# A change to a kernel

A Trainium2 kernel in raw Bass for eight cores. Each change is traced through the code before it is run; then its result is given, and at the end why.

## The inputs

From the reference program:

~~~python
D_MODEL = 1024
BATCH = 8
SEQ = 2048
DEPTH = 1
DEC_BATCH = 32
DEC_SEQ = 16
PAST_LEN = 1024
CHUNK = 64
HEAD_DIM = 64
N_Q_HEADS = (D_MODEL // 2) // HEAD_DIM
N_KV_HEADS = 2
GQA_GROUP = N_Q_HEADS // N_KV_HEADS
WINDOW = 128
WIN_CHUNKS = WINDOW // CHUNK
ATTN_WIDTH = N_Q_HEADS * HEAD_DIM
KV_WIDTH = N_KV_HEADS * HEAD_DIM
POOL_WINDOWS = (2, 4, 8, 16)
N_POOL_GROUPS = len(POOL_WINDOWS)
POOL_WIDTH = D_MODEL // 2
POOL_GROUP_WIDTH = POOL_WIDTH // N_POOL_GROUPS
POOL_PAD = max(POOL_WINDOWS) - 1
MIX_WIDTH = ATTN_WIDTH + POOL_WIDTH
IN_WIDTH = ATTN_WIDTH + 2 * KV_WIDTH + POOL_WIDTH
D_FF = ((8 * D_MODEL + 3 * 256 - 1) // (3 * 256)) * 256
PLE_DIM = 256
N_BUCKETS = 32
MAX_DISTANCE = 128
RMS_EPS = 1e-6
MASK_VALUE = -1e30
def setup_inputs(seed: int = 0) -> dict:
    key = jax.random.key(seed)
    ks = jax.random.split(key, 24)
    nrm = lambda k, shape, s=1.0: jax.random.normal(k, shape, jnp.float32) * s
    win_rows = min(WINDOW, PAST_LEN)
    return {
        "x_prompt": nrm(ks[0], (BATCH, SEQ, D_MODEL)),
        "x_sample": nrm(ks[1], (DEC_BATCH, DEC_SEQ, D_MODEL)),
        "cache_k": nrm(ks[2], (DEPTH, DEC_BATCH, win_rows, N_KV_HEADS, HEAD_DIM)),
        "cache_v": nrm(ks[3], (DEPTH, DEC_BATCH, win_rows, N_KV_HEADS, HEAD_DIM)),
        "state_pool": nrm(ks[4], (DEPTH, DEC_BATCH, POOL_PAD, POOL_WIDTH)),
        "p_prompt": nrm(ks[5], (DEPTH, BATCH, SEQ, PLE_DIM)),
        "p_sample": nrm(ks[6], (DEPTH, DEC_BATCH, DEC_SEQ, PLE_DIM)),
        "rel_bias_table": nrm(ks[7], (N_BUCKETS, N_Q_HEADS), 0.5),
        "g_mix_pre": 1.0 + nrm(ks[8], (DEPTH, D_MODEL), 0.05),
        "w_in": nrm(ks[9], (DEPTH, D_MODEL, IN_WIDTH), D_MODEL ** -0.5),
        "attn_sinks": nrm(ks[10], (DEPTH, N_Q_HEADS), 0.5),
        "w_pool": nrm(ks[11], (DEPTH, N_POOL_GROUPS, POOL_GROUP_WIDTH, POOL_GROUP_WIDTH), POOL_GROUP_WIDTH ** -0.5),
        "pool_scale": 1.0 + nrm(ks[12], (DEPTH, POOL_WIDTH), 0.05),
        "w_out": nrm(ks[13], (DEPTH, MIX_WIDTH, D_MODEL), MIX_WIDTH ** -0.5),
        "g_mix_post": 1.0 + nrm(ks[14], (DEPTH, D_MODEL), 0.05),
        "g_ffn_pre": 1.0 + nrm(ks[15], (DEPTH, D_MODEL), 0.05),
        "w_ffn_gate": nrm(ks[16], (DEPTH, D_MODEL, D_FF), D_MODEL ** -0.5),
        "w_ffn_up": nrm(ks[17], (DEPTH, D_MODEL, D_FF), D_MODEL ** -0.5),
        "w_ffn_down": nrm(ks[18], (DEPTH, D_FF, D_MODEL), D_FF ** -0.5),
        "g_ffn_post": 1.0 + nrm(ks[19], (DEPTH, D_MODEL), 0.05),
        "w_ple": nrm(ks[20], (DEPTH, PLE_DIM, D_MODEL), PLE_DIM ** -0.5),
        "w_ple_gate": nrm(ks[21], (DEPTH, D_MODEL, D_MODEL), D_MODEL ** -0.5),
    }
~~~

## The kernel

This version passes the check below. Parts that the changes do not touch are left out, as marked.

~~~python
import contextlib
import itertools
import math
import numpy as np
import concourse.bass as bass
import concourse.mybir as mybir
from concourse.bass_utils import run_bass_kernel_spmd
F32 = mybir.dt.float32
BF16 = mybir.dt.bfloat16
AF = mybir.ActivationFunctionType
ALU = mybir.AluOpType
AX = mybir.AxisListType
# ... lines 13 to 16 left out
DFF = 2816
NFC = DFF // 128
# ... lines 19 to 56 left out
        self.done = [()] * 8
        self.place = {}
    def take(self, key, bank, *done):
        before = self.done[bank]
        self.uses[bank] += 1
        self.done[bank] = done
        self.place[key] = (bank, self.uses[bank])
        return before
    def bank(self, key):
        return self.place[key][0]
    def filled(self, key):
        return self.place[key][1]
def numbered(keys):
    return {k: n + 1 for n, k in enumerate(keys)}
def build_program():
# ... lines 72 to 79 left out
    table = din("table", (32, 8))
# ... lines 81 to 86 left out
    c_onehot = din("c_onehot", (32, 256)); c_ident = din("c_ident", (128, 128))
# ... lines 88 to 93 left out
    place = {"at": 16512}
    END = 229344
    def sb(name, shape, dtype):
        size = math.prod(shape[1:]) * (4 if dtype == F32 else 2)
        t = nc.alloc_sbuf_tensor_at(name, list(shape), dtype, offset=place["at"])
        place["at"] += (size + 31) // 32 * 32
        assert place["at"] <= END, (name, place["at"])
        return t
    BLK = (4, 4, 4, 4, 6)
    wg = [sb("wg%d" % i, [128, 8, 512], BF16) for i in range(4)]
    wu = [sb("wu%d" % i, [128, 8, 512], BF16) for i in range(4)]
# ... lines 105 to 113 left out
    wA = sb("wA", [128, 8, 1280], BF16)
    hT0_at = place["at"]
    hT = [sb("hT0", [128, 8, 256], BF16), sb("hT1", [128, 8, 320], BF16)]
    uT = sb("uT", [128, 4, 272], F32)
    winA = sb("winA", [128, 4, 272], F32)
    winB = sb("winB", [128, 4, 272], F32)
    uTs = sb("uTs", [128, 16, 32], F32)
    dT = sb("dT", [128, 4, 320], BF16)
    kT_at = place["at"]
    kT = sb("kT", [128, 2048], BF16)
    qT = [sb("qT%d" % i, [128, 4, 4, 64], BF16) for i in range(2)]
    V = sb("V", [128, 8, 192], BF16)
    qs = sb("qs", [128, 4, 4, 16], BF16)
    ksT = sb("ksT", [128, 4, 144], BF16)
# ... lines 128 to 134 left out
    Pn = [sb("Pn%d" % i, [128, 4, 256], BF16) for i in range(2)]
    PnT0 = sb("PnT0", [128, 512], BF16)
    PnT1 = sb("PnT1", [128, 512], BF16)
    attn_end = place["at"]
# ... lines 139 to 145 left out
    tmp_at = place["at"]
# ... lines 147 to 152 left out
    tb32 = sb("tb32", [128, 8], F32)
    oh = sb("oh", [128, 256], F32)
# ... lines 155 to 163 left out
    junk_mp = [nc.alloc_sbuf_tensor_at("junk_mp%d" % i, [128, 512], BF16, offset=tmp_at + 1024 * i) for i in range(2)]
    wplf = nc.alloc_sbuf_tensor_at("wplf", [128, 4, 128], F32, offset=Sb1_at)
# ... lines 166 to 194 stand in the diff
    PF = [PQ[i // 2][:, (i % 2) * 512:(i % 2 + 1) * 512] for i in range(8)]
    S4 = PQ[0].rearrange("p (b c) -> p b c", b=2)[:, :, 0:386].rearrange("p b (a t) -> p b a t", a=2)
    w_in_v = w_in.rearrange("(k p) c -> p k c", p=128)
    wgv = w_gate.rearrange("(k p) c -> p k c", p=128)
    wuv = w_up.rearrange("(k p) c -> p k c", p=128)
# ... lines 200 to 206 left out
    def slot_len(s):
        return 320 if s == 7 else 256
    NITEM = 36
    LAG = 2
    STEPS = 36 + LAG + 3
    GROUPS = ((0, 1, 2), (3, 4, 5), (6, 7, 8), (9, 10, 11), (12, 13), (14, 15, 16))
    GN = [sum(rows_of(t) for t in g) for g in GROUPS]
# ... lines 214 to 217 left out
    def first_col(a):
# ... lines 219 to 238 stand in the diff
    N_exp = numbered((a, k) for a in range(NITEM) for k in range(4 if a < 32 else 1))
# ... lines 240 to 242 left out
    def act_done(g, c):
        return NFC * g + c + 1
    with contextlib.ExitStack() as stack:
        def sem(name):
            return stack.enter_context(nc.semaphore(name))
# ... lines 248 to 251 left out
        ld_wA = [sem("ld_wA%d" % i) for i in range(2)]
        ld_wpl = sem("ld_wpl"); ld_wo = sem("ld_wo"); ld_wpg = sem("ld_wpg"); ld_wpe = sem("ld_wpe")
        ld_wg = [sem("ld_wg%d" % i) for i in range(5)]
        ld_wu = [sem("ld_wu%d" % i) for i in range(5)]
        ld_wd = [sem("ld_wd%d" % i) for i in range(3)]
# ... lines 257 to 269 left out
        g_rs = {k: sem("g_rs_" + k) for k in KINDS}
        d_hT = {"n1": sem("d_h1"), "n2": sem("d_h2")}
        d_pn = sem("d_pn"); d_x1 = sem("d_x1"); g_hb = sem("g_hb"); d_hb = sem("d_hb"); a_hb = sem("a_hb")
        a_qk = sem("a_qk"); d_u = sem("d_u"); a_v = sem("a_v"); a_ck = sem("a_ck"); d_us = sem("d_us"); d_stg = sem("d_stg")
# ... lines 274 to 280 stand in the diff
        block = stack.enter_context(nc.Block())
        def tensor(pe):
            def norm_transposes(kind, t, bank):
                n = t if kind == "n1" else 17 + t
                rows = rows_of(t)
                for s, v in P.take((kind, t), bank, (d_hT[kind], t + 1)):
                    pe.wait_ge(s, v)
                pe.wait_ge(*hb_done(n))
# ... lines 289 to 307 stand in the diff
                for s, v in P.take(("v", t), bank, (a_v, t + 1)):
                    pe.wait_ge(s, v)
                if t == 0:
                    pe.wait_ge(ld_wA[1], 16)
                a, b_ = slot_cols(t)
                h = hT[slot_of(t) % 2]
                if t < 16:
                    for k in range(8):
                        m = pe.matmul(PF[bank][:, 0:128], h[:, k, a:b_], wA[:, k, 640:768], start=(k == 0), stop=(k == 7))
                else:
                    for b in range(4):
                        for k in range(8):
                            m = pe.matmul(PF[bank][0:16, b * 128:(b + 1) * 128], h[:, k, a + 16 * b:a + 16 * b + 16], wA[:, k, 640:768],
                                          start=(k == 0), stop=(k == 7))
                m.then_inc(full[bank], 1)
# ... lines 323 to 418 left out
            def w_out_rows(t):
# ... lines 420 to 425 left out
                for hf in range(2):
                    bank = next(ring)
                    for sm, v in P.take(("mp", t, hf), bank, (d_x1, 2 * t + hf + 1)):
                        pe.wait_ge(sm, v)
                    for j in range(8):
                        src = aT[s % 2] if j < 4 else plT[s % 2]
                        m = pe.matmul(PF[bank][0:b_ - a, :], src[:, j % 4, a:b_], wo[:, j, hf * 512:(hf + 1) * 512], start=(j == 0), stop=(j == 7))
# ... lines 433 to 444 stand in the diff
                for k in range(8):
                    m = pe.matmul(PF[gbank][:, 0:n], wg[blk][:, k, cc:cc + 128], hT2[:, k, 0:n], start=(k == 0), stop=(k == 7))
                m.then_inc(full[gbank], 1)
# ... lines 448 to 454 left out
            def down(g, j):
# ... lines 456 to 458 left out
                for hf in range(2):
                    for s, v in P.take(("fp", t, hf), bank + hf, (d_x2, t + 1)):
                        pe.wait_ge(s, v)
# ... lines 462 to 469 stand in the diff
            def ple_transposes(t):
# ... lines 471 to 509 left out
            pe.wait_ge(ld_tab, 32)
            pe.matmul(PF[bank][0:8, 0:256], tb32[0:32, :], oh[0:32, :], start=True, stop=True).then_inc(full[bank], 1)
# ... lines 512 to 525 stand in the diff
                for s, v in P.take(("bias", pi), bank, (d_bias, pi // 2 + 1)):
# ... lines 527 to 535 left out
            for n in range(STEPS):
# ... lines 537 to 562 stand in the diff
                    last_rows(n - 28)
                if 0 <= n - LAG < NITEM:
                    p_times_v(n - LAG)
                if n in WO_AT and WO_AT[n] == 16:
# ... lines 567 to 573 stand in the diff
                    if c % 5 == 3 and c // 5 < len(before):
                        ple_rows(before[c // 5])
                after = GROUPS[g + 1] if g < 5 else ()
# ... lines 577 to 589 left out
        def scalar(act):
            def full_of(key):
                act.wait_ge(full[P.bank(key)], P.filled(key))
            def row_squares(kind, t):
                rows = rows_of(t)
                n = t if kind == "n1" else 17 + t
                c = stat(kind, t)
                if kind == "n1":
                    src = xn[t % 3]
                    act.wait_ge(ld_xn[t % 3], 16 * (t // 3 + 1))
                else:
                    src = xn[0]
                    act.wait_ge(ld_x1, 16 * (t + 1))
                if n > 1:
                    full_of(("n1", n - 2) if n - 2 < 17 else ("n2", n - 19))
                act.activation(out=hb[n % 2][0:rows, :], in_=src[0:rows, :], func=AF.Square, scale=1.0 / 32.0,
                               accum_out=stats[0:rows, c:c + 1]).then_inc(a_sq[kind], 1)
            def norm_rows(kind, t):
                rows = rows_of(t)
                n = t if kind == "n1" else 17 + t
                c = stat(kind, t)
                src = xn[t % 3] if kind == "n1" else xn[0]
                act.wait_ge(g_rs[kind], t + 1)
                act.activation(out=hb[n % 2][0:rows, :], in_=src[0:rows, :], func=AF.Copy, scale=stats[0:rows, c + 4:c + 5]).then_inc(a_hb, 1)
            def mix_squares(t):
# ... lines 615 to 618 left out
                for hf in range(2):
                    key = ("mp", t, hf)
                    full_of(key)
                    if t > 0:
# ... lines 623 to 642 stand in the diff
                if t < 16:
                    if t == 0:
                        act.wait_ge(d_clear, 1)
                    if t >= 8:
                        full_of(("O", 2 * t - 13))
                    act.activation(out=V[:, t % 8, :].rearrange("p (a c) -> p a c", c=64)[:, 0:3:2, :],
                                   in_=PF[b][:, 0:128].rearrange("p (a c) -> p a c", c=64), func=AF.Copy).then_inc(a_v, 1)
                else:
                    act.activation(out=Vsn[0:16, :, :], in_=PF[b][0:16, :].rearrange("p (b c) -> p b c", b=4), func=AF.Copy).then_inc(a_v, 1)
# ... lines 652 to 658 left out
            def exps(a):
# ... lines 660 to 662 left out
                for pi in range(4 if a < 32 else 1):
                    act.activation(out=Sb[a % 2][:, pi, 0:1 + nk], in_=Sb[a % 2][:, pi, 0:1 + nk], func=AF.Exp, bias=stats[:, c0 + pi:c0 + pi + 1],
                                   scale=1.0, accum_out=stats[:, c0 + 4 + pi:c0 + 5 + pi]).then_inc(a_P, 1)
            def p_copy(a):
                if has_past(a):
                    full_of(("T", a))
                    n = 512 if a < 32 else 128
                    act.activation(out=PnT0[:, 0:n], in_=PSB[2][:, 0:n], func=AF.Copy).then_inc(a_pt, 1)
            def o_copy(a):
# ... lines 672 to 677 stand in the diff
                full_of(key)
                if g + c > 0:
                    act.wait_ge(d_act, act_done(g, c) - 1)
                act.activation(out=sg[:, 0:GN[g]], in_=PF[b][:, 0:GN[g]], func=AF.Silu).then_inc(a_sg, 1)
# ... lines 682 to 706 left out
            def ple_tanh(t):
# ... lines 708 to 711 left out
# ... lines 712 to 717 stand in the diff
            act.dma_start(out=sel[0:8, :, :], in_=c_sel.rearrange("h (k p) -> h k p", k=5)).then_inc(ld_sink, 16)
# ... lines 719 to 735 stand in the diff
                    pool_copy(i - 1)
                if n == 5:
                    full_of(("ck",))
# ... lines 739 to 767 stand in the diff
                    if c % 5 == 1 and c // 5 < len(before):
                        ple_copy(before[c // 5])
                    if c % 5 == 3 and c // 5 < len(before):
                        ple_tanh(before[c // 5])
                    if c in (15, 18) and after:
                        row_squares("n2", after[(c - 15) // 3])
                if len(after) > 2:
                    row_squares("n2", after[2])
                for t in GROUPS[g]:
# ... lines 777 to 789 left out
        def vector(dve):
            def full_of(key):
                dve.wait_ge(full[P.bank(key)], P.filled(key))
            def norm_cols(kind, t):
                rows = rows_of(t)
                key = (kind, t)
                full_of(key)
                if kind == "n1":
                    a, b_ = slot_cols(t)
# ... lines 799 to 805 stand in the diff
                    b_ = a + rows
                    dst = hT2
# ... lines 808 to 811 left out
            def first_rows(t):
                dve.wait_ge(g_rs["n1"], t + 1)
                if t > 1:
                    full_of(("n1", t - 2))
                c = stat("n1", t)
                dve.tensor_scalar(out=hb[t % 2][:], in0=xn[t % 3][:], scalar1=stats[:, c + 4:c + 5], scalar2=None, op0=ALU.mult).then_inc(d_hb, 1)
# ... lines 818 to 825 left out
            def mix_residual(t):
                rows = rows_of(t)
                c = stat("mp", t)
                dve.wait_ge(g_rs["mp"], t + 1)
                dve.wait_ge(ld_xr[t % 2], 16 * (t // 2 + 1))
                for hf in range(2):
                    hs = slice(hf * 512, (hf + 1) * 512)
# ... lines 833 to 845 stand in the diff
# ... lines 846 to 897 left out
            def state_rows(j):
                for (pi, c1, c2) in ((0, 0, 512), (1, 512, 768)):
                    key = ("stg", j, pi)
# ... lines 901 to 906 stand in the diff
                dve.wait_ge(a_sg, act_done(g, c))
                full_of(uk)
# ... lines 909 to 942 left out
            for i in (0, 2):
                full_of(("gcol", i))
# ... lines 945 to 959 stand in the diff
# ... lines 960 to 965 left out
            for n in range(STEPS):
                i, cc = n // 4, n % 4
                if 0 <= n - 1 < NITEM:
                    reciprocals(n - 1)
                if n < NITEM:
# ... lines 971 to 982 stand in the diff
# ... lines 983 to 985 left out
                if i < 8 and cc in (1, 2):
                    for w in WINDOWS[i]:
                        window_diff(w, 2 * (cc - 1))
                        window_diff(w, 2 * (cc - 1) + 1)
# ... lines 990 to 1006 stand in the diff
# ... lines 1007 to 1021 left out
        def gpsimd(pool):
            def full_of(key):
                pool.wait_ge(full[P.bank(key)], P.filled(key))
# ... lines 1025 to 1038 left out
            def load_gate_up(blk):
                c0, n = 512 * blk, 128 * BLK[blk]
# ... lines 1041 to 1047 stand in the diff
                L, per = (256, 1) if p == 0 else (16, 4)
                a, b = (winA[:], winB[:]) if p == 0 else (winS[0][:], winS[1][:])
# ... lines 1050 to 1059 stand in the diff
                    pool.wait_ge(g_step, N_step[w, k - 1])
                pool.tensor_tensor(out=dst[:, g0:, 2 * step:16 + L], in0=src[:, g0:, 2 * step:16 + L], in1=src[:, g0:, step:16 + L - step],
                                   op=ALU.add).then_inc(g_step, 1)
            def normalise(a):
                nk = keys_of(a)[1]
                c0 = stat("at", a)
# ... lines 1066 to 1074 left out
            def norm_rows(kind, t):
                rows = rows_of(t)
                n = t if kind == "n1" else 17 + t
                c = stat(kind, t)
                src = xn[t % 3] if kind == "n1" else xn[0]
                rstd(kind, t)
                pool.wait_ge(g_rs[kind], t + 1)
                if n > 1:
                    full_of(("n1", n - 2) if n - 2 < 17 else ("n2", n - 19))
                pool.tensor_tensor(out=hb[n % 2][0:rows, :], in0=src[0:rows, :], in1=stats[0:rows, c + 4:c + 5].to_broadcast([rows, 1024]),
                                   op=ALU.mult).then_inc(g_hb, 1)
# ... lines 1086 to 1100 left out
            for n in range(STEPS):
                i, cc = n // 4, n % 4
# ... lines 1103 to 1106 left out
                if i < 8 and cc < 2:
# ... lines 1108 to 1129 stand in the diff
            load_down(2)
            pool.wait_ge(st_x1[1], 16 * 8)
            pool.dma_start(out=wpg[:], in_=w_pg.rearrange("(k p) c -> p k c", p=128)).then_inc(ld_wpg, 16)
            pool.dma_start(out=wpe[:], in_=w_ple.rearrange("(k p) c -> p k c", p=128)).then_inc(ld_wpe, 16)
# ... lines 1134 to 1147 left out
        def sync(sp):
            def xn_load(t):
                if t >= 3:
                    sp.wait_ge(*hb_done(t - 3))
                src = x_p[t * 128:(t + 1) * 128, :] if t < 16 else x_s[:, :]
                sp.dma_start(out=xn[t % 3][0:rows_of(t), :], in_=src).then_inc(ld_xn[t % 3], 16)
# ... lines 1154 to 1158 left out
            def x1_store(t):
# ... lines 1160 to 1166 stand in the diff
                if t >= 3:
# ... lines 1168 to 1170 left out
            def y_store(t):
                sp.wait_ge(d_y, t + 1)
                dst = y_p[t * 128:(t + 1) * 128, :] if t < 16 else y_s[:, :]
                sp.dma_start(out=dst, in_=xs2[t % 3][0:rows_of(t), :]).then_inc(st_y[t % 3], 16)
# ... lines 1175 to 1182 stand in the diff
            sp.wait_ge(d_rsb, 1)
            sp.dma_start(out=rb_dram[:, :], in_=rsb[0:8, :]).then_inc(st_rb, 16)
            xn_load(3)
            sp.wait_ge(st_rb, 16)
# ... lines 1187 to 1208 stand in the diff
# ... lines 1209 to 1258 left out
    ck, cv, sp = f(cache_k)[0], f(cache_v)[0], f(state_pool)[0]
# ... lines 1260 to 1284 left out
~~~

## The check

Each version is built for the chip and then run in the instruction-level simulator with its race detector on. The run must end, and the outputs must be finite and agree with the reference within bounds. A version can fail by a data race, a semaphore race, a deadlock, NaN or inf, wrong values, a read of memory that it has not written, or a refusal by the build. The simulator fills memory that was never written with NaN and refuses most reads of bytes that still belong to an earlier tile. The race detector takes semaphore waits and drains, with what follows from them, as order. Queue order serves between TensorE's matmuls and transposes, except in the row-tile case below; on another engine it does not order a compute instruction's write after an earlier compute instruction's read, whatever the distance. It also counts as data races, when nothing orders them, two engines on one PSUM bank and 32-partition quadrant, reads included; two matmuls from different row tiles of one tiling mode into one bank and quadrant; and two Pool instructions in which different Q7 cores both read or both write the same 16 partitions, the cores being counted from each operand's start partition. A wait on an engine's compute instruction covers its earlier compute instructions. Most reads of SBUF or PSUM bytes last written under another tensor's name are refused, padding included.

## Change 1, to the kernel above

~~~diff
--- before.py
+++ after.py
@@ -166,29 +166,29 @@
     winS = [nc.alloc_sbuf_tensor_at("winS%d" % i, [128, 16, 32], F32, offset=hT0_at + 2048 * i) for i in range(2)]
     place["at"] = zone
     actT = sb("actT", [128, NFC, 384], BF16)
-    hT2 = sb("hT2", [128, 8, 384], BF16)
-    wd_a = sb("wd_a", [128, 10, 1024], BF16)
     wg.append(sb("wg4", [128, 8, 768], BF16))
     wu.append(sb("wu4", [128, 8, 768], BF16))
-    wd_b = sb("wd_b", [128, 4, 1024], BF16)
-    pT = [sb("pT%d" % i, [128, 2, 128], BF16) for i in range(2)]
+    wd_a = sb("wd_a", [128, 6, 1024], BF16)
+    wd_b = sb("wd_b", [128, 8, 1024], BF16)
     pbf = [sb("pbf%d" % i, [128, 256], BF16) for i in range(2)]
-    assert place["at"] <= attn_end
-    place["at"] = attn_end
     wd_c = sb("wd_c", [128, 8, 1024], BF16)
-    wpg = sb("wpg", [128, 8, 1024], BF16)
-    wpe = sb("wpe", [128, 2, 1024], BF16)
     x2b_at = place["at"]
     x2b = sb("x2b", [128, 1024], BF16)
     x2T = sb("x2T", [128, 8, 128], BF16)
+    assert place["at"] <= tmp_at + 2048
+    hT2 = nc.alloc_sbuf_tensor_at("hT2", [128, 8, 384], BF16, offset=tmp_at + 2048)
+    place["at"] = tmp_at + 8192
+    wpg = sb("wpg", [128, 8, 1024], BF16)
+    wpe = sb("wpe", [128, 2, 1024], BF16)
     sg = sb("sg", [128, 384], F32)
+    pT = [sb("pT%d" % i, [128, 2, 128], BF16) for i in range(2)]
     sig_x2 = nc.alloc_sbuf_tensor_at("sig_x2", [128, 1024], F32, offset=x2b_at)
     sig_hb = nc.alloc_sbuf_tensor_at("sig_hb", [128, 1024], F32, offset=hb_at)
     xs2 = [xn[1], xn[2], xr0]
     def sig(t):
         return sig_x2 if t < 14 else sig_hb
     def wd(c):
-        return wd_a[:, c, :] if c < 10 else wd_b[:, c - 10, :] if c < 14 else wd_c[:, c - 14, :]
+        return wd_a[:, c, :] if c < 6 else wd_b[:, c - 6, :] if c < 14 else wd_c[:, c - 14, :]
     PSQ = [nc.alloc_psum_tensor("PS%d" % i, [128, 2048], BF16) for i in range(4)]
     PQ = [PSQ[i][:].bitcast(F32) for i in range(4)]
     PSB = [PSQ[i // 2][:, (i % 2) * 1024:(i % 2 + 1) * 1024] for i in range(8)]
@@ -219,20 +219,35 @@
         return 0 if a >= 32 else 128 if a < 2 else 64 * (a % 2)
     def has_past(a):
         return a >= 2
-    N1_AT = {4 * (t // 2 - 2) + 2 + t % 2: t for t in range(4, 14)}
-    N1_AT.update({21: 14, 22: 15, 23: 16})
+    SQ1_AT, HB1_AT, TR1_AT = {}, {}, {}
+    for t in range(4, 14):
+        n0 = 4 * (t // 2 - 2)
+        SQ1_AT[max(n0 - 1, 0) if t % 2 == 0 else n0 + 2] = t
+        HB1_AT[n0 + 1 + 2 * (t % 2)] = t
+        TR1_AT[n0 + 2 + 2 * (t % 2)] = t
+    SQ1_AT.update({19: 14, 21: 15, 22: 16})
+    HB1_AT.update({20: 14, 22: 15, 23: 16})
+    TR1_AT.update({21: 14, 23: 15, 24: 16})
+    SQ2_AT, HB2_AT, TR2_AT = {24: 0, 26: 1, 28: 2}, {25: 0, 27: 1, 29: 2}, {26: 0, 28: 1, 30: 2}
     WO_AT = {4 * (t // 2 + 1) + 2 + 2 * (t % 2): t for t in range(16)}
     WO_AT[35 + LAG + 1] = 16
-    N2_AT = {30: 0, 32: 1, 34: 2}
     FP_BANK = {t: (0, 4)[j] if len(g) == 2 else (0, 2, 0)[j] if g[0] == 14 else (0, 2, 4)[j] for g in GROUPS for j, t in enumerate(g)}
+    GU_AT = {30: ((), (0,)), 31: ((1,), (2,)), 32: ((), (3,)), 33: ((4,), (5,)), 34: ((), (6,)), 35: ((7,), (8,)),
+             36: ((9,), ()), 37: ((10,), (11,)), 38: ((12,), (13,)), 39: ((14,), (15,))}
+    EARLY = 16
+    ZG = [((4, 0), (1, 2), (3,), (5, 6), (7, 8)) if s < 7 else tuple((oc,) for oc in (4, 0, 1, 2, 3, 5, 6, 7, 8)) for s in range(8)]
+    def z_of(s, *ocs):
+        return [z for z in ZG[s] if z[0] in ocs]
+    def z_key(s, oc):
+        return ("z", s, [z for z in ZG[s] if oc in z][0])
     def stat(kind, n):
         base, ring_n, width = {"n1": (0, 4, 8), "mp": (32, 4, 8), "at": (64, 4, 16), "n2": (128, 4, 8), "fp": (160, 4, 8)}[kind]
         return base + width * (n % ring_n)
     HALF = 255
     P = PsumCounts()
     ring = itertools.cycle((3, 4, 5, 6, 7))
-    N_qk = numbered((s, oc, p) for s in range(8) for oc in ((4, 0, 1, 2, 3)) for p in range(2 if s == 7 else 1))
-    N_u = numbered((s, oc, p) for s in range(8) for oc in (5, 6, 7, 8) for p in range(2 if s == 7 else 1))
+    N_qk = numbered((s, oc, p) for s in range(8) for oc in ((4, 0, 1, 3) if s < 7 else (4, 0, 1, 2, 3)) for p in range(2 if s == 7 else 1))
+    N_u = numbered((s, z[0], p) for s in range(8) for z in z_of(s, 5, 6, 7, 8) for p in range(2 if s == 7 else 1))
     N_t0 = numbered(a for a in range(NITEM) if has_past(a))
     PL = [((0, 1), (2, 3)) if s < 7 else ((0,), (1,), (2,), (3,)) for s in range(8)]
     N_pl = numbered((s, gs) for s in range(8) for gs in PL[s])
@@ -274,7 +289,7 @@
         g_step = sem("g_step"); d_fix = sem("d_fix"); d_dm = sem("d_dm"); d_dt = sem("d_dt"); d_uc = sem("d_uc"); a_pl = sem("a_pl")
         d_sk = sem("d_sk"); d_S = sem("d_S"); d_m = sem("d_m"); a_P = sem("a_P"); d_r = sem("d_r"); g_Pn = sem("g_Pn")
         a_pt = sem("a_pt"); d_pt = sem("d_pt"); a_o = sem("a_o")
-        a_sg = sem("a_sg"); d_act = sem("d_act"); d_fp = sem("d_fp"); d_x2 = sem("d_x2")
+        a_sg = sem("a_sg"); d_sg = sem("d_sg"); d_act = sem("d_act"); d_fp = sem("d_fp"); d_x2 = sem("d_x2")
         a_x2b = sem("a_x2b"); a_x2T = sem("a_x2T"); d_pT = sem("d_pT"); a_sig = sem("a_sig"); d_t3 = sem("d_t3"); d_y = sem("d_y")
         def hb_done(n):
             return (d_hb, n + 1) if n < 4 else (a_hb, n - 3) if n < 20 else (g_hb, n - 19)
@@ -289,19 +304,20 @@
                 for k in range(8):
                     m = pe.transpose(PSB[bank][:, k * 128:k * 128 + rows], hb[n % 2][0:rows, k * 128:(k + 1) * 128], ident[0:rows, 0:rows])
                 m.then_inc(full[bank], 1)
-            def proj(s, oc):
+            def proj(s, z):
                 n = slot_len(s)
                 bank = next(ring)
                 last = 1 if s == 7 else 0
-                done = (a_qk, N_qk[s, oc, last]) if oc < 5 else (d_u, N_u[s, oc, last])
-                for sm, v in P.take(("z", s, oc), bank, done):
+                done = (a_qk, N_qk[s, z[-1] if s == 7 or z != (1, 2) else 1, last]) if z[0] < 5 else (d_u, N_u[s, z[0], last])
+                for sm, v in P.take(("z", s, z), bank, done):
                     pe.wait_ge(sm, v)
                 pe.wait_ge(d_hT["n1"], 17 if s == 7 else 2 * s + 2)
                 if s == 0:
-                    pe.wait_ge(ld_wA[0 if oc < 5 else 1], 16)
-                wc = (oc if oc < 5 else oc + 1) * 128
-                for k in range(8):
-                    m = pe.matmul(PF[bank][:, 0:n], wA[:, k, wc:wc + 128], hT[s % 2][:, k, 0:n], start=(k == 0), stop=(k == 7))
+                    pe.wait_ge(ld_wA[0 if z[0] < 5 else 1], 16)
+                for j, oc in enumerate(z):
+                    wc = (oc if oc < 5 else oc + 1) * 128
+                    for k in range(8):
+                        m = pe.matmul(PF[bank][:, j * n:(j + 1) * n], wA[:, k, wc:wc + 128], hT[s % 2][:, k, 0:n], start=(k == 0), stop=(k == 7))
                 m.then_inc(full[bank], 1)
             def v_rows(t):
                 bank = next(ring)
@@ -433,12 +449,15 @@
                     m.then_inc(full[bank], 1)
             def gate_up(g, c):
                 n = GN[g]
-                gbank, ubank = (0, 1) if c % 2 == 0 else (2, 3)
+                if g == 0 and c < EARLY:
+                    gbank, ubank = next(ring), next(ring)
+                else:
+                    gbank, ubank = (0, 1) if c % 2 == 0 else (2, 3)
                 blk = min(c // 4, 4)
                 cc = (c - 4 * blk) * 128
                 if c == 0:
                     pe.wait_ge(d_hT["n2"], GROUPS[g][-1] + 1)
-                for s, v in P.take(("g", g, c), gbank, (a_sg, act_done(g, c))):
+                for s, v in P.take(("g", g, c), gbank, (d_sg, c + 1) if g == 0 and c < EARLY else (a_sg, act_done(g, c))):
                     pe.wait_ge(s, v)
                 if g == 0 and cc == 0:
                     pe.wait_ge(ld_wg[blk], 16)
@@ -462,8 +481,8 @@
                     for c in range(NFC):
                         if j == 0 and hf == 0:
                             pe.wait_ge(d_act, act_done(g, c))
-                            if g == 0 and c in (0, 10, 14):
-                                pe.wait_ge(ld_wd[(0, 10, 14).index(c)], 16)
+                            if g == 0 and c in (0, 6, 14):
+                                pe.wait_ge(ld_wd[(0, 6, 14).index(c)], 16)
                         m = pe.matmul(PF[bank + hf][0:rows, :], actT[:, c, j * 128:j * 128 + rows], wd(c)[:, hf * 512:(hf + 1) * 512],
                                       start=(c == 0), stop=(c == NFC - 1))
                     m.then_inc(full[bank + hf], 1)
@@ -512,14 +531,8 @@
             pe.wait_ge(d_ident, 1)
             norm_transposes("n1", 0, next(ring))
             norm_transposes("n1", 1, next(ring))
-            for oc in (4, 0, 1, 2, 3):
-                proj(0, oc)
-            norm_transposes("n1", 2, next(ring))
-            norm_transposes("n1", 3, next(ring))
-            v_rows(0)
-            v_rows(1)
-            for oc in (5, 6, 7, 8):
-                proj(0, oc)
+            for z in z_of(0, 4, 1, 3):
+                proj(0, z)
             pe.wait_ge(ld_j2, 16); pe.wait_ge(ld_hk, 48)
             for pi in (0, 2):
                 bank = next(ring)
@@ -537,26 +550,37 @@
                 i, cc = n // 4, n % 4
                 if n < NITEM:
                     scores(n)
-                if n - 1 in N1_AT:
-                    norm_transposes("n1", N1_AT[n - 1], next(ring))
-                if n - 1 in N2_AT:
-                    norm_transposes("n2", N2_AT[n - 1], next(ring))
+                if n == 0:
+                    norm_transposes("n1", 2, next(ring))
+                    norm_transposes("n1", 3, next(ring))
+                    v_rows(0)
+                    v_rows(1)
+                    for z in z_of(0, 5, 7):
+                        proj(0, z)
                 if i < 7:
-                    for oc in ((), (4, 0), (3,), (5, 6))[cc]:
-                        proj(i + 1, oc)
+                    for z in z_of(i + 1, *((), (4, 0), (3,), (5, 6))[cc]):
+                        proj(i + 1, z)
+                for c in GU_AT.get(n, ((), ()))[0]:
+                    gate_up(0, c)
                 if 0 <= n - LAG < NITEM:
                     p_transposes(n - LAG)
                 if 1 <= i < 9 and cc == 0:
                     pool_map(i - 1)
+                if n in TR1_AT:
+                    norm_transposes("n1", TR1_AT[n], next(ring))
+                if n in TR2_AT:
+                    norm_transposes("n2", TR2_AT[n], next(ring))
                 if n == 5:
                     sample_caches()
                 if n in WO_AT and WO_AT[n] < 16:
                     w_out_rows(WO_AT[n])
                 if i < 7:
-                    for oc in ((), (1, 2), (), (7, 8))[cc]:
-                        proj(i + 1, oc)
+                    for z in z_of(i + 1, *((), (1, 2), (), (7, 8))[cc]):
+                        proj(i + 1, z)
                     if cc in (1, 3):
                         v_rows(2 * i + 2 + cc // 2)
+                for c in GU_AT.get(n, ((), ()))[1]:
+                    gate_up(0, c)
                 if n == 27:
                     v_rows(16)
                 if n in (28, 29):
@@ -567,7 +591,7 @@
                     w_out_rows(16)
             for g in range(6):
                 before = GROUPS[g - 1] if g > 0 else ()
-                for c in range(NFC):
+                for c in range(EARLY if g == 0 else 0, NFC):
                     gate_up(g, c)
                     if c % 5 == 1 and c // 5 < len(before):
                         ple_transposes(before[c // 5])
@@ -623,20 +647,27 @@
                         act.wait_ge(a_sq["mp"], 2 * t + hf - 1)
                     act.activation(out=junk_mp[hf][0:rows, :], in_=PF[P.bank(key)][0:rows, :], func=AF.Square, scale=1.0 / 32.0,
                                    accum_out=stats[0:rows, c + hf:c + hf + 1]).then_inc(a_sq["mp"], 1)
-            def qk_copy(s, oc):
-                key = ("z", s, oc)
+            def qk_copy(s, z):
+                key = ("z", s, z)
                 b = P.bank(key)
+                n = slot_len(s)
                 full_of(key)
-                if oc < 4:
-                    act.activation(out=qT[s % 2][:, :, oc, :], in_=PF[b][:, 0:256].rearrange("p (c q) -> p c q", q=64), func=AF.Copy,
-                                   scale=0.125).then_inc(a_qk, 1)
-                    if s == 7:
-                        act.activation(out=qs[:, :, oc, :], in_=PF[b][:, 256:320].rearrange("p (c q) -> p c q", q=16), func=AF.Copy,
+                if z == (1, 2):
+                    act.activation(out=qT[s % 2][:, :, 1:3, :].rearrange("p c j q -> p j c q"), in_=PF[b][:, 0:512].rearrange("p (j c q) -> p j c q", j=2, q=64),
+                                   func=AF.Copy, scale=0.125).then_inc(a_qk, 1)
+                    return
+                for j, oc in enumerate(z):
+                    zs = PF[b][:, j * n:(j + 1) * n]
+                    if oc < 4:
+                        act.activation(out=qT[s % 2][:, :, oc, :], in_=zs[:, 0:256].rearrange("p (c q) -> p c q", q=64), func=AF.Copy,
                                        scale=0.125).then_inc(a_qk, 1)
-                else:
-                    act.activation(out=kT[:, s * 256:(s + 1) * 256], in_=PF[b][:, 0:256], func=AF.Copy).then_inc(a_qk, 1)
-                    if s == 7:
-                        act.activation(out=ksT[:, :, 128:144], in_=PF[b][:, 256:320].rearrange("p (b t) -> p b t", t=16), func=AF.Copy).then_inc(a_qk, 1)
+                        if s == 7:
+                            act.activation(out=qs[:, :, oc, :], in_=zs[:, 256:320].rearrange("p (c q) -> p c q", q=16), func=AF.Copy,
+                                           scale=0.125).then_inc(a_qk, 1)
+                    else:
+                        act.activation(out=kT[:, s * 256:(s + 1) * 256], in_=zs[:, 0:256], func=AF.Copy).then_inc(a_qk, 1)
+                        if s == 7:
+                            act.activation(out=ksT[:, :, 128:144], in_=zs[:, 256:320].rearrange("p (b t) -> p b t", t=16), func=AF.Copy).then_inc(a_qk, 1)
             def v_copy(t):
                 full_of(("v", t))
                 b = P.bank(("v", t))
@@ -672,6 +703,12 @@
                 full_of(("O", a))
                 s, col, nq = (a // 4, (a % 4) * 64, 64) if a < 32 else (7, 256 + 16 * (a - 32), 16)
                 act.activation(out=aT[s % 2][:, :, col:col + nq], in_=PF[2][:, 0:4 * nq].rearrange("p (j q) -> p j q", j=4), func=AF.Copy).then_inc(a_o, 1)
+            def half_tanh(c):
+                key = ("g", 0, c)
+                full_of(key)
+                if c > 0:
+                    act.wait_ge(d_act, c)
+                act.activation(out=sg[:, 0:GN[0]], in_=PF[P.bank(key)][:, 0:GN[0]], func=AF.Tanh, scale=0.5).then_inc(a_sg, 1)
             def silu(g, c):
                 key = ("g", g, c)
                 b = P.bank(key)
@@ -712,6 +749,8 @@
                 if t > 14:
                     act.wait_ge(d_t3, t)
                 act.activation(out=sig(t)[0:rows, :], in_=PQ[2][0:rows, :], func=AF.Tanh, scale=0.5).then_inc(a_sig, 1)
+            act.dma_start(out=tb32[0:32, :], in_=table[:, :]).then_inc(ld_tab, 16)
+            act.dma_start(out=oh[0:32, :], in_=c_onehot[:, :]).then_inc(ld_tab, 16)
             for j, gsrc in enumerate((g_mix_pre, g_ffn_pre)):
                 act.dma_start(out=gtmp2[j][0:8, :], in_=bass.AP(tensor=gsrc.tensor, offset=0, ap=[[128, 8], [1, 128]])).then_inc(ld_gcol[j], 16)
             act.dma_start(out=snk[0:8, :], in_=bass.AP(tensor=sinks.tensor, offset=0, ap=[[1, 8], [1, 1]])).then_inc(ld_sink, 16)
@@ -719,17 +758,17 @@
             act.dma_start(out=j2[:], in_=c_j2.rearrange("p (k q) -> p k q", k=2)).then_inc(ld_j2, 16)
             for t in range(4):
                 row_squares("n1", t)
-            for oc in (4, 0, 1, 2, 3):
-                qk_copy(0, oc)
-            v_copy(0)
-            v_copy(1)
+            for z in z_of(0, 4, 1, 3):
+                qk_copy(0, z)
             for n in range(STEPS):
                 i, cc = n // 4, n % 4
                 if 0 <= n - LAG - 1 < NITEM:
                     o_copy(n - LAG - 1)
                 if i < 7:
-                    for oc in ((), (4, 0), (3,), ())[cc]:
-                        qk_copy(i + 1, oc)
+                    for z in z_of(i + 1, *((), (4, 0), (3,), ())[cc]):
+                        qk_copy(i + 1, z)
+                for c in GU_AT.get(n, ((), ()))[0]:
+                    half_tanh(c)
                 if 0 <= n - LAG < NITEM:
                     p_copy(n - LAG)
                 if 1 <= i < 9 and cc == 0:
@@ -739,29 +778,34 @@
                     act.activation(out=ksT[:, :, 0:128], in_=PSB[P.bank(("ck",))][:, 0:512].rearrange("p (b t) -> p b t", b=4), func=AF.Copy).then_inc(a_ck, 1)
                 if n < NITEM:
                     exps(n)
+                if n == 0:
+                    v_copy(0)
+                    v_copy(1)
                 if i < 7 and cc == 1:
-                    qk_copy(i + 1, 1)
-                    qk_copy(i + 1, 2)
+                    for z in z_of(i + 1, 1, 2):
+                        qk_copy(i + 1, z)
+                if n in HB1_AT:
+                    norm_rows("n1", HB1_AT[n])
+                if n in HB2_AT:
+                    norm_rows("n2", HB2_AT[n])
                 if n in WO_AT and WO_AT[n] < 16:
                     mix_squares(WO_AT[n])
                 if i < 7 and cc in (1, 3):
                     v_copy(2 * i + 2 + cc // 2)
                 if n == 27:
                     v_copy(16)
-                if n in N1_AT:
-                    norm_rows("n1", N1_AT[n])
-                if n in N2_AT:
-                    norm_rows("n2", N2_AT[n])
-                if n + 1 in N1_AT:
-                    row_squares("n1", N1_AT[n + 1])
-                if n + 1 in N2_AT:
-                    row_squares("n2", N2_AT[n + 1])
+                if n in SQ1_AT:
+                    row_squares("n1", SQ1_AT[n])
+                if n in SQ2_AT:
+                    row_squares("n2", SQ2_AT[n])
+                for c in GU_AT.get(n, ((), ()))[1]:
+                    half_tanh(c)
                 if n - 1 in WO_AT and WO_AT[n - 1] == 16:
                     mix_squares(16)
             for g in range(6):
                 before = GROUPS[g - 1] if g > 0 else ()
                 after = GROUPS[g + 1] if g < 5 else ()
-                for c in range(NFC):
+                for c in range(EARLY if g == 0 else 0, NFC):
                     if c % 5 == 0 and c // 5 < len(before):
                         ple_cast(before[c // 5])
                     silu(g, c)
@@ -799,7 +843,7 @@
                     s = slot_of(t)
                     dst = hT[s % 2]
                     if s >= 2:
-                        full_of(("z", s - 2, 8))
+                        full_of(z_key(s - 2, 8))
                 else:
                     g = [g for g in range(6) if t in GROUPS[g]][0]
                     a = 128 * GROUPS[g].index(t)
@@ -833,13 +877,16 @@
                     dve.wait_ge(d_pn, 2 * t + hf + 1)
                     dve.scalar_tensor_tensor(out=xr[t % 2][0:rows, hs], in0=PF[P.bank(("mp", t, hf))][0:rows, :], scalar=stats[0:rows, c + 4:c + 5],
                                              in1=xr[t % 2][0:rows, hs], op0=ALU.mult, op1=ALU.add).then_inc(d_x1, 1)
-            def u_copy(s, oc):
-                key = ("z", s, oc)
+            def u_copy(s, z):
+                key = ("z", s, z)
                 b = P.bank(key)
+                g0, ng = z[0] - 5, len(z)
                 full_of(key)
-                dve.tensor_copy(out=uT[:, oc - 5, 16:272], in_=PF[b][:, 0:256]).then_inc(d_u, 1)
-                if s == 7:
-                    dve.tensor_copy(out=uTs[:, 4 * (oc - 5):4 * (oc - 4), 16:32], in_=PF[b][:, 256:320].rearrange("p (b t) -> p b t", t=16)).then_inc(d_u, 1)
+                if s < 7:
+                    dve.tensor_copy(out=uT[:, g0:g0 + ng, 16:272], in_=PF[b][:, 0:ng * 256].rearrange("p (g t) -> p g t", g=ng)).then_inc(d_u, 1)
+                else:
+                    dve.tensor_copy(out=uT[:, g0, 16:272], in_=PF[b][:, 0:256]).then_inc(d_u, 1)
+                    dve.tensor_copy(out=uTs[:, 4 * g0:4 * g0 + 4, 16:32], in_=PF[b][:, 256:320].rearrange("p (b t) -> p b t", t=16)).then_inc(d_u, 1)
             def window_diff(w, gi):
                 s, p = w
                 win = ((winA, winB) if p == 0 else winS)[gi % 2]
@@ -901,6 +948,16 @@
                     rows = rows_of(15 + j)
                     full_of(key)
                     dve.tensor_copy(out=xn[1 + j][0:rows, c1:c2], in_=PF[P.bank(key)][0:rows, 0:c2 - c1]).then_inc(d_stg, 1)
+            def times_both(c):
+                n = GN[0]
+                gk, uk = ("g", 0, c), ("u", 0, c)
+                dve.wait_ge(a_sg, c + 1)
+                dve.scalar_tensor_tensor(out=sg[:, 0:n], in0=sg[:, 0:n], scalar=1.0, in1=PF[P.bank(gk)][:, 0:n], op0=ALU.add, op1=ALU.mult).then_inc(d_sg, 1)
+                full_of(uk)
+                if c == 0:
+                    full_of(("stg", 1, 1))
+                dve.wait_ge(d_sg, c + 1)
+                dve.scalar_tensor_tensor(out=actT[:, c, 0:n], in0=sg[:, 0:n], scalar=0.5, in1=PF[P.bank(uk)][:, 0:n], op0=ALU.mult, op1=ALU.mult).then_inc(d_act, 1)
             def times_up(g, c):
                 n = GN[g]
                 uk = ("u", g, c)
@@ -945,15 +1002,11 @@
                 dve.tensor_copy(out=gcol[i][:], in_=PF[P.bank(("gcol", i))][:, 0:8]).then_inc(d_gcol, 1)
             full_of(("rel",))
             dve.tensor_copy(out=rsb[0:8, :], in_=PF[P.bank(("rel",))][0:8, 0:256]).then_inc(d_rsb, 1)
-            for t in range(4):
+            for t in range(2):
                 first_rows(t)
                 norm_cols("n1", t)
-                if t == 1:
-                    for z in (V, Pn[0], Pn[1]):
-                        dve.memset(z[:], 0.0).then_inc(d_clear, 1)
-            dve.wait_ge(g_init, 1)
-            for oc in (5, 6, 7, 8):
-                u_copy(0, oc)
+            for z in (V, Pn[0], Pn[1]):
+                dve.memset(z[:], 0.0).then_inc(d_clear, 1)
             for pi in (0, 2):
                 full_of(("bias", pi))
                 dve.tensor_copy(out=bias[:, pi:pi + 2, 1:193], in_=PF[P.bank(("bias", pi))][:, 0:384].rearrange("p (a t) -> p a t", a=2)).then_inc(d_bias, 1)
@@ -971,12 +1024,21 @@
                     biased_max(n)
                 if n - 1 in WO_AT and WO_AT[n - 1] < 16:
                     mix_residual(WO_AT[n - 1])
+                if n == 0:
+                    for t in (2, 3):
+                        first_rows(t)
+                        norm_cols("n1", t)
+                    dve.wait_ge(g_init, 1)
+                    for z in z_of(0, 5, 7):
+                        u_copy(0, z)
+                for c in GU_AT.get(n, ((), ()))[0]:
+                    times_both(c)
                 if 0 <= n - LAG < NITEM:
                     p_copy(n - LAG)
-                if n - 1 in N1_AT:
-                    norm_cols("n1", N1_AT[n - 1])
-                if n - 1 in N2_AT:
-                    norm_cols("n2", N2_AT[n - 1])
+                if n in TR1_AT:
+                    norm_cols("n1", TR1_AT[n])
+                if n in TR2_AT:
+                    norm_cols("n2", TR2_AT[n])
                 if n == 5:
                     full_of(("spx",))
                     dve.tensor_copy(out=uTs[:].rearrange("p (g b) t -> p g b t", g=4)[:, :, :, 1:16],
@@ -990,17 +1052,19 @@
                 if i < 7 and cc == 3:
                     dve.tensor_copy(out=uT[:, :, 0:16], in_=uT[:, :, 256:272]).then_inc(d_uc, 1)
                     dve.wait_ge(d_uc, i + 1)
-                    for oc in (5, 6, 7, 8):
-                        u_copy(i + 1, oc)
+                    for z in z_of(i + 1, 5, 6, 7, 8):
+                        u_copy(i + 1, z)
                 if n in WO_AT and WO_AT[n] < 16:
                     mix_scale(WO_AT[n])
                 if n - 1 in WO_AT and WO_AT[n - 1] == 16:
                     mix_scale(16)
+                for c in GU_AT.get(n, ((), ()))[1]:
+                    times_both(c)
             mix_residual(16)
             for g in range(6):
                 before = GROUPS[g - 1] if g > 0 else ()
                 after = GROUPS[g + 1] if g < 5 else ()
-                for c in range(NFC):
+                for c in range(EARLY if g == 0 else 0, NFC):
                     times_up(g, c)
                     if c % 5 == 1 and c // 5 < len(before):
                         ple_copy(before[c // 5])
@@ -1041,7 +1105,7 @@
                 pool.dma_start(out=wg[blk][:], in_=wgv[:, :, c0:c0 + n]).then_inc(ld_wg[blk], 16)
                 pool.dma_start(out=wu[blk][:], in_=wuv[:, :, c0:c0 + n]).then_inc(ld_wu[blk], 16)
             def load_down(i):
-                dst, c0, n = ((wd_a, 0, 10), (wd_b, 10, 4), (wd_c, 14, 8))[i]
+                dst, c0, n = ((wd_a, 0, 6), (wd_b, 6, 8), (wd_c, 14, 8))[i]
                 pool.dma_start(out=dst[:], in_=w_down[c0 * 128:(c0 + n) * 128, :].rearrange("(k p) c -> p k c", p=128)).then_inc(ld_wd[i], 16)
             def window_sum(w, k):
                 s, p = w
@@ -1050,10 +1114,10 @@
                 src, dst = ((uT[:] if p == 0 else uTs[:], a), (a, b), (b, a), (a, b))[k]
                 step, g0 = 1 << k, k * per
                 if k == 0:
-                    pool.wait_ge(d_u, N_u[s, 8, p])
+                    pool.wait_ge(d_u, N_u[s, 8 if s == 7 else 7, p])
                     if p == 1:
                         pool.wait_ge(d_us, 1)
-                        full_of(("z", 6, 8))
+                        full_of(z_key(6, 8))
                     elif s > 0:
                         pool.wait_ge(d_dt, N_dt[(s - 1, 0), 3])
                 else:
@@ -1108,22 +1172,21 @@
                     for w in WINDOWS[i]:
                         for k in ((0, 1), (2, 3))[cc]:
                             window_sum(w, k)
-                if n in N1_AT:
-                    rstd("n1", N1_AT[n])
-                if n in N2_AT:
-                    rstd("n2", N2_AT[n])
+                if n in HB1_AT:
+                    rstd("n1", HB1_AT[n])
+                if n in HB2_AT:
+                    rstd("n2", HB2_AT[n])
                 if n in (4, 8, 12, 16):
                     load_gate_up(n // 4 - 1)
-                if n == 32 + LAG:
+                if n == 31:
                     full_of(("stg", 1, 1))
                     pool.wait_ge(d_dt, N_dt[(7, 1), 3])
+                    load_gate_up(4)
+                if n == 34:
+                    full_of(("S", 31, 1)); full_of(("pl", 7, (3,)))
                     load_down(0)
-                    full_of(("O", 31))
-                    c0 = 512 * 4
-                    pool.dma_start(out=wg[4][:], in_=wgv[:, :, c0:c0 + 768]).then_inc(ld_wg[4], 16)
                 if n == 36 + LAG:
                     full_of(("O", 35))
-                    pool.dma_start(out=wu[4][:], in_=wuv[:, :, c0:c0 + 768]).then_inc(ld_wu[4], 16)
                     load_down(1)
             full_of(("mp", 16, 1))
             pool.wait_ge(d_x1, 34)
@@ -1160,7 +1223,7 @@
                 sp.wait_ge(d_x1, 2 * (t + 1))
                 sp.dma_start(out=sc_x[t, 0:rows_of(t), :], in_=xr[t % 2][0:rows_of(t), :]).then_inc(st_x1[t % 2], 16)
             def x1_load(t):
-                sp.wait_ge(*hb_done(16 + t))
+                sp.wait_ge(*hb_done(16 + t if t > 0 else 15))
                 sp.wait_ge(st_x1[t % 2], 16 * (t // 2 + 1))
                 sp.dma_start(out=xn[0][0:rows_of(t), :], in_=sc_x[t, 0:rows_of(t), :]).then_inc(ld_x1, 16)
             def xs_load(t):
@@ -1175,8 +1238,6 @@
             xn_load(0)
             sp.dma_start(out=identf[:], in_=c_ident[:, :]).then_inc(ld_identf, 16)
             xn_load(1)
-            sp.dma_start(out=tb32[0:32, :], in_=table[:, :]).then_inc(ld_tab, 16)
-            sp.dma_start(out=oh[0:32, :], in_=c_onehot[:, :]).then_inc(ld_tab, 16)
             xn_load(2)
             sp.dma_start(out=wplf[:], in_=w_pool.rearrange("g d e -> d g e")).then_inc(ld_wpl, 16)
             sp.dma_start(out=psb[:], in_=bass.AP(tensor=pool_scale.tensor, offset=0, ap=[[0, 128], [128, 4], [1, 128]])).then_inc(ld_wpl, 16)
@@ -1187,22 +1248,24 @@
             for hh in range(2):
                 sp.dma_start(out=Hk[hh * 64:(hh + 1) * 64, :, :], in_=bass.AP(tensor=rb_dram.tensor, offset=hh * 256, ap=[[1, 64], [512, 4], [1, 192]])).then_inc(ld_hk, 16)
             sp.dma_start(out=Hks[:], in_=bass.AP(tensor=rb_dram.tensor, offset=48, ap=[[256, 8], [1, 16], [1, 144]])).then_inc(ld_hk, 16)
+            sp.wait_ge(ld_wA[1], 16)
             xn_load(4)
             sp.dma_start(out=invc[:], in_=c_invc[:, :]).then_inc(ld_invc, 16)
             sp.dma_start(out=spx[0:15, :, :], in_=spool.rearrange("b t c -> t b c")).then_inc(ld_spx, 16)
+            xn_load(5)
             xr_load(0)
             sp.dma_start(out=gb[:], in_=bass.AP(tensor=g_mix_post.tensor, offset=0, ap=[[0, 128], [1, 1024]])).then_inc(ld_gb[0], 16)
             xr_load(1)
-            for t in range(5, 27):
+            for t in range(6, 27):
                 if t <= 16:
                     xn_load(t)
-                if t == 22:
+                if t == 20:
                     x1_load(1)
-                if t == 24:
+                if t == 21:
                     x1_load(2)
                 if 0 <= t - 10 <= 16:
                     x1_store(t - 10)
-                if t == 20:
+                if t == 18:
                     x1_load(0)
                 if 2 <= t - 8 <= 16:
                     xr_load(t - 8)
~~~

### Trace

1. Hunks in order.
- SBUF map: `hT2` moves to `tmp_at + 2048`; `wd_a` becomes 6 chunks, `wd_b` 8; `wg4`/`wu4` move ahead of them; `wpg`, `wpe`, `sg`, `pT` move.
- Tables: `SQ1_AT`/`HB1_AT`/`TR1_AT` and the n2 trio replace `N1_AT`/`N2_AT`; `GU_AT` with `EARLY = 16` is new; `ZG`, `z_of`, `z_key` pair projections; `N_qk`, `N_u` shrink.
- New semaphore `d_sg`.
- TensorE: `proj` fills a bank with two projections; gate/up chunks 0 to 15 of group 0 run inside the step loop on ring banks 3 to 7.
- ScalarE: `qk_copy` by z, `half_tanh`, table DMAs, reordered norms.
- VectorE: `u_copy` by z, `times_both`, rows 2 and 3 at n=0, `g_init` wait later.
- Pool: `load_gate_up(4)` at n=31, `load_down(0)` at 34, `load_down(1)` at 38.
- SP: load order; `x1_load(0)` waits on row 15.

2. SBUF map. The start `zone` is not printed, so overlaps are relative. From it: `actT` 0–16896, `wg4` to 29184, `wu4` to 41472, `wd_a` to 53760, `wd_b` to 70144, `pbf` to 71168, `wd_c` to 87552, `x2b`/`x2T` to 91648, guarded by an assert. If `zone` is the start of `wA` (20480 bytes), `wg4`/`wu4` cover hT, uT, winA and part of winB. Their load waits `full_of(("stg", 1, 1))` and `d_dt` of (7,1), which come after the last readers. `wd_a` then covers dT, kT and part of qT; `full_of(("S", 31, 1)); full_of(("pl", 7, (3,)))` come after the last score that reads kT and qT and the last pool map. `wd_b` waits on O 35. The temporaries under the new `hT2` are partly left out; that overlap cannot be settled here.

3. Do pairings and counts agree? For s=0, z is (4,0), (1,2), (3,). Copies number 4→1, 0→2, (1,2)→3, 3→4, matching `N_qk` over (4,0,1,3). `proj` asks for index 0, 1 or 3. For s=7 every z is single and has two copies, matching p in range(2). `d_u` gives two increments per slot below 7 and eight at slot 7; Pool waits on 7, or on 8 for slot 7. The second projection's `start` clears bits over the bank, but the first has finished accumulating and, as the Trainium skill says under PSUM, data is not cleared. Counts agree.

4. Is hb reuse ordered? t=4: SQ at 0, HB at 1, TR at 2. t=6: SQ at 3 waits `full_of(("n1", 4))`, done at 2. t=13: SQ 18, HB 19, TR 20. t=15: SQ 21 waits n1 13. t=16: SQ 22 waits n1 14, HB 23, TR 24. n2 t=0: SQ 24 waits n1 15 (TR 23); t=2: SQ 28 waits n2 0 (TR 26). Each wait names a transpose of an earlier step.

5. Is `x1_load(0)` safe with `hb_done(15)`? It overwrites xn[0]; row 15 uses xn[15 % 3] = xn[0], and row 16 uses xn[1]. `a_hb` 12 is row 15. `x1_load(1)` at SP t=20 waits `a_hb` 14, met at ScalarE n=25, which needs only `x1_load(0)` from SP t=18. No circle.

6. `g_init` is now waited on after the bias copies. What Pool initialises is left out, so a conflict with `bias` cannot be shown.

7. Arithmetic of the early gate: sg = (tanh(x/2)+1)·x, then 0.5·sg·up, which is silu(x)·up. Each `scalar_tensor_tensor` has one PSUM tensor input. `half_tanh(c)` waits `d_act` c before overwriting sg, and the second operation waits `d_sg` c+1. At c=16, `silu` waits `d_act` 16, and `a_sg` already stands at 16. Values and numbering hold.

8. Ring banks for early gate/up. Each take waits for the release of the use five takes earlier. Call the bank of TR2 row 2 at n=30 position 0. Then at n=30: mp12 takes 1, 2; g0 3; u0 4. At n=31: g1 0 (`d_hT` 3), u1 1, which needs `d_x1` 25. VectorE at n=31 runs `mix_residual(12)` before `times_both(1)`, so this is met. g2 takes 2, u2 3.

9. n=32: four pool maps take 4, 0, 1, 2; mp13 takes 3, 4; g3 0, u3 1. n=33: g4 2, u4 3, needing residual 13, again before `times_both(4)`. At n=35, u7 follows mp14's first half; at n=37, u11 follows mp15's first half. In both, the residual runs in the same step, before `times_both`. Middle trips clear because of `if n - 1 in WO_AT and WO_AT[n - 1] < 16`.

10. Last trips: row 16 is excluded from that condition. `WO_AT[35 + LAG + 1] = 16` gives n=38. TensorE at n=38 issues chunks 12 and 13, and at the end of the step `w_out_rows(16)`, whose halves take `next(ring)` twice with releases `(d_x1, 33)` and `(d_x1, 34)`. Call those ring places r and r+1.

11. At n=39 `GU_AT` is ((14,), (15,)). No score, projection, transpose or pool map takes a bank there: `NITEM` is 36, `i` is 9, and `TR2_AT` ends at 30. So `gbank, ubank = next(ring), next(ring)` gives g14 r+2, u14 r+3, g15 r+4, u15 r+5. The ring has five banks, so u15 receives the bank of ("mp", 16, 0). `P.take` returns `self.done[bank]`, which is (`d_x1`, 33).

12. Who raises `d_x1` to 33? Rows 0 to 15 give 32 increments. The 33rd is the first half of `mix_residual(16)`, which on VectorE stands after `for n in range(STEPS)`, and `STEPS` is 41. Within the loop at n=39 VectorE runs `mix_scale(16)`, then `times_both(15)`. Its first operation can finish, since g15's bank is released by u13. Then `full_of(uk)` waits for the u15 matmuls.

13. So TensorE waits for `d_x1` 33 before u15, and VectorE waits for u15 before it can reach the instruction that raises it. The Trainium skill describes VectorE's queue as strict FIFO, so the residual cannot pass the blocked wait. The up half's take is in left-out lines 448 to 454; if it waits on what `take` returns, as every printed take does, the cycle is closed. Without that wait, the u15 matmul would overwrite the bank before the residual's read of it.

14. Remaining places: `after` and `before` loops start at c=16 for g=0 on TensorE, ScalarE and VectorE alike. c=16 has blk 4 and cc 0, so `ld_wg[4]` is waited on. `c in (0, 6, 14)` matches the new `load_down` splits.

15. Weighing: the cycle between u15 and `mix_residual(16)` depends on fixed ring arithmetic and holds on every schedule. The unseen temporaries under `hT2` and the late `g_init` wait are only possible faults. The forecast is a hang near step 39, with TensorE waiting on `d_x1` and VectorE on the up bank.

Verdict before the run: it deadlocks (chance of passing: 5 in 100).

### Result

The version deadlocked.

~~~text
DeadlockException: Deadlock detected!
simulate(): machine quiescent with 5 timeline(s) still parked — deadlock:
  Core 0: PE waits for DVE, DVE waits for PE.
  Core 0: PE is stuck at I-2831 (EventSemaphore, just before kernel.py:472): d_x1 (Sem182) is 32 and must be >= 33. DVE I-8942 (TensorScalarPtr, kernel.py:878) would add 1, but comes 6 instructions after I-8936, where DVE is stuck; 1 more instruction would add to it.
  Core 0: DVE is stuck at I-8936 (EventSemaphore, just before kernel.py:960): bank_full4 (Sem104) is 35 and must be >= 36. PE I-2839 (Matmult, kernel.py:472) would add 1, but comes 8 instructions after I-2831, where PE is stuck; 39 more instructions would add to it.
  Core 0: ACT is stuck at I-7391 (EventSemaphore, just before kernel.py:718): bank_full0 (Sem100) is 36 and must be >= 37. PE I-2849 (Matmult, kernel.py:465) would add 1, but comes 18 instructions after I-2831, where PE is stuck; 64 more instructions would add to it.
  Core 0: SP is stuck at I-10260 (EventSemaphore, just before kernel.py:1224): d_x1 (Sem182) is 32 and must be >= 34. DVE I-8942 (TensorScalarPtr, kernel.py:878) would add 1, but comes 6 instructions after I-8936, where DVE is stuck; 1 more instruction would add to it.
  Core 0: PL is stuck at I-9927 (EventSemaphore, just before kernel.py:1109): d_x1 (Sem182) is 32 and must be >= 34. DVE I-8942 (TensorScalarPtr, kernel.py:878) would add 1, but comes 6 instructions after I-8936, where DVE is stuck; 1 more instruction would add to it.
~~~

## Trying a fix

Steps 11 to 13 hold: PE's `d_x1` 32 against 33 is the take by u15; DVE's `bank_full4` 35 against 36 is `full_of(uk)`. Separately, starting c at `EARLY` skips ScalarE's `c in (15, 18)` square for row 3 in group 0; step 14 overlooked it.

~~~diff
--- before.py
+++ after.py
@@ -814,5 +814,5 @@
                     if c % 5 == 3 and c // 5 < len(before):
                         ple_tanh(before[c // 5])
-                    if c in (15, 18) and after:
+                    if c in (EARLY if g == 0 else 15, 18) and after:
                         row_squares("n2", after[(c - 15) // 3])
                 if len(after) > 2:
@@ -1059,7 +1059,7 @@
                 if n - 1 in WO_AT and WO_AT[n - 1] == 16:
                     mix_scale(16)
+                    mix_residual(16)
                 for c in GU_AT.get(n, ((), ()))[1]:
                     times_both(c)
-            mix_residual(16)
             for g in range(6):
                 before = GROUPS[g - 1] if g > 0 else ()
~~~

The residual now precedes `times_both(15)`. The message shows Pool and SP already waiting for its 34th increment, so its inputs need nothing from chunk 15. Row 3 is squared at c=16, still index 0, before row 4 at 18. The chief risk is a fault that the hang hid: the temporaries under `hT2`, the new weight places, or a left-out line that also counts on chunks 0 to 15. Chance of passing: 77 in 100.

The patched version passed the check.

The pass confirms both edits together. Neither was run alone, so the row 3 hunk has no run of its own, and nothing was run on a chip. It is a cure: the residual moves ahead of the wait it blocked, and `GU_AT` stays whole; chunk 15's VectorE work now queues behind it. "Its inputs need nothing from chunk 15" is false: ScalarE's `mix_squares(16)` stands behind `half_tanh(15)`, which needs the gate half, though not the up half.

## Why change 1 failed

An engine must not wait for a bank's next user while the release of its previous user stands later in its own queue. This comes from the waits that `P.take` returns and from VectorE's strict FIFO. Before the change, VectorE reached every gate/up chunk after `mix_residual(16)`. The second rule is that work keyed to a loop index vanishes when the loop starts past that index. A chip would hang too, since the waits cannot be met.

The trace in hindsight. Steps 10 to 13 decided it, with the right cause. Step 4 is false in "Each wait names a transpose of an earlier step": `SQ1_AT` puts row 4 at n=0, where it waits for ("n1", 2), transposed in that same n=0.

Step 13 rested on the left-out take of the up half, which the message settles, and step 9 on `pool_map`'s unseen takes.

Step 14 found the three loops alike and missed what ScalarE's skips: `row_squares` for row 3, keyed to c=15. Its effect alone was not run. The doubts of steps 2 and 6, `hT2` and `g_init`, are not settled by the deadlock; the patched version keeps those lines and passes.

To carry over. When work is pulled forward onto a shared bank ring, number the takes through the last trips and check that each release is issued on its engine's queue before that engine waits for the new user. When a loop's start index is raised, check every trigger keyed to a skipped index.
